# A change to a kernel

A Trainium2 kernel in raw Bass. Each change is traced through the code before it is run; then its result is given, and at the end why.

## The inputs

From the reference program:

~~~python
D_MODEL = 1024
BATCH = 1
SEQ = 512
DEPTH = 2
N_MIXERS = 2
N_GLA_LAYERS = (DEPTH + 1) // 2
N_SWA_LAYERS = DEPTH // 2
GLA_HEADS = 4
GLA_DK = D_MODEL // 2
GLA_DV = D_MODEL
GLA_HK = GLA_DK // GLA_HEADS
GLA_HV = GLA_DV // GLA_HEADS
GLA_GATE_RANK = 16
GLA_GATE_NORMALIZER = 16.0
GLA_CHUNK = 64
GLA_IN = 2 * GLA_DK + 2 * GLA_DV + GLA_GATE_RANK
SWA_HEAD_DIM = 64
SWA_Q_HEADS = D_MODEL // SWA_HEAD_DIM
SWA_GROUP = 8
SWA_KV_HEADS = SWA_Q_HEADS // SWA_GROUP
SWA_WINDOW = 128
SWA_BLOCK = SWA_WINDOW
SWA_IN = (SWA_Q_HEADS + 2 * SWA_KV_HEADS) * SWA_HEAD_DIM
D_FF = 4 * D_MODEL
NORM_EPS = 1e-6
POOL_WINDOWS = (2, 4, 8, 16)
POOL_GROUP = D_MODEL // 8
POOL_WIDTH = POOL_GROUP * len(POOL_WINDOWS)
SSM_D_INNER = D_MODEL
SSM_HEAD_DIM = 64
SSM_HEADS = SSM_D_INNER // SSM_HEAD_DIM
SSM_GROUPS = 2
SSM_STATE = 128
SSM_CONV = 4
SSM_CHUNK = 128
SSM_CONV_DIM = SSM_D_INNER + 2 * SSM_GROUPS * SSM_STATE
EVEN_IN = POOL_WIDTH + SSM_D_INNER + SSM_CONV_DIM + SSM_HEADS
def setup_inputs(seed=0):
    out = dict(first_inputs(seed))
    for name, value in second_inputs(seed + 1).items():
        if name != "x":
            out[name + "_2"] = value
    return out
def setup_inputs(seed=0):
    import zlib
    import numpy as np
    out = dict(_drawn_inputs(seed))
    spreads = {}
    factors = {'gla_b_gate_up': 8.0,
     'swa_sinks': 7.274,
     'pool_scale_2': 3.714,
     'conv_b_2': 8.0,
     'd_skip_2': 8.0,
     'ssm_norm_w_2': 4.522,
     'q_norm_w_2': 8.0,
     'kv_norm_w_2': 5.023,
     'fgate_b_2': 29.944}
    for name, (base, spread) in spreads.items():
        noise = np.random.default_rng([zlib.crc32(name.encode()), seed]).standard_normal(out[name].shape)
        drawn = base * np.exp(spread * noise) if base else spread * noise
        out[name] = __import__('jax').numpy.asarray(drawn.astype(out[name].dtype))
    for name, factor in factors.items():
        out[name] = (out[name] * factor).astype(out[name].dtype)
    return out
~~~

## The kernel

This version passes the check below. Parts that the changes do not touch are left out, as marked.

~~~python
import itertools
from contextlib import ExitStack
from dataclasses import dataclass
import numpy as np
import concourse.bass as bass
from concourse import mybir
F32 = mybir.dt.float32
F32R = mybir.dt.float32r
U32 = mybir.dt.uint32
BF16 = mybir.dt.bfloat16
ALU = mybir.AluOpType
ACT = mybir.ActivationFunctionType
# ... lines 13 to 26 left out
V_MIXPRE, V_MLPPRE, V_BQ, V_BK, V_BV, V_PSC, V_CW, V_CB, V_SN, V_QN, V_KN = 0, 16, 32, 40, 41, 42, 46, 94, 106, 114, 118
# ... lines 28 to 45 left out
    half = 16
# ... lines 47 to 58 left out
        self.sem, self.n, self.at = sem, 0, {}
    def tick(self, *key, by=1):
        self.n += by
        if key:
            self.at[key] = self.n
        return by
    def name(self, *key):
        self.at[key] = self.n
# ... lines 67 to 69 left out
    def wait_ge(self, sig, *key):
        value = sig.n if not key else sig.at[key] if self.counted else sig.at.get(key, 0)
        if self.passed.get(sig, 0) < value:
            self.passed[sig] = value
            self.e.wait_ge(sig.sem, value)
# ... lines 75 to 80 left out
def program(nc, d, out):
    with ExitStack() as ctx:
# ... lines 83 to 201 left out
        sc = Sig(ctx.enter_context(nc.semaphore("scalar_done")))
        ve = Sig(ctx.enter_context(nc.semaphore("vector_done")))
# ... lines 204 to 212 left out
        BA, BB = [0, 1, 2, 3], [4, 5, 6, 7]
# ... lines 214 to 221 left out
        def vcol(c):
            return VC[:, c:c + 1]
# ... lines 224 to 251 left out
        def weight_hi(e, w, i):
# ... lines 253 to 258 left out
            e.activation(WH[:, s, 0:n], WS[:, s, 0:n], ACT.Copy).then_inc(hi.sem, hi.tick(i))
# ... lines 260 to 323 left out
                    q.then_inc(mm.sem, mm.tick("used", i0 + kc))
                yield HEAD - 1
            k1 = nk - tail
            for kc in range(k0, k1):
                w.wait_ge(lo, i0 + kc)
                for half in range(2):
                    for at in ready(kc, half):
                        w.wait_ge(*at)
                n = count(kc)
                turns = [(kc, m) for m in range(n)]
                if late and kc < 2:
                    turns = ([(0, 0), (0, 1)], [(1, 0), (1, 1), (0, 2), (0, 3), (1, 2), (1, 3)])[kc]
                for k, m in turns:
                    if k == 0 and held.get(banks[m]):
                        w.wait_ge(*held[banks[m]])
                    q = three(k, m)
                    if k == nk - 1:
                        q.then_inc(mm.sem, mm.tick("done", name, m))
                    elif m == n - 1:
                        q.then_inc(mm.sem, mm.tick("used", i0 + k))
                if kc == nk - 1:
                    mm.name("used", i0 + kc)
                yield kc
            for m in range(count(k1) if tail else 0):
                for kc in range(k1, nk):
                    w.wait_ge(lo, i0 + kc)
                    for half in range(2):
                        for at in ready(kc, half):
                            w.wait_ge(*at)
                    if kc == 0 and held.get(banks[m]):
                        w.wait_ge(*held[banks[m]])
                    q = three(kc, m)
                    if kc == nk - 1:
                        q.then_inc(mm.sem, mm.tick("done", name, m))
                    elif m == count(kc) - 1:
                        q.then_inc(mm.sem, mm.tick("used", i0 + kc))
                yield "bank", m
            if tail:
                mm.name("used", i0 + nk - 1)
        def narrow(e, w, name, src, b, xs, ready, held):
            if name not in first:
                first[name] = i = len(stream)
                rows = src[:, :].rearrange("(k p) c -> p k c", p=P)
                stream.append([(0, 384, rows[:, :, 3072:3088], 0), (0, 384, rows[:, :, 3056:3088], 16),
                               (384, 80, src[0:P, 0:80])])
                beside.add(i)
            i = first[name]
            w.wait_ge(lo, i)
            w.wait_ge(*held[b])
            for kc in range(8):
                for half in range(2):
                    for at in ready(kc, half):
                        w.wait_ge(*at)
                for x in xs[kc]:
                    q = e.matmul(PS[b][:, :], WH[:, i % NS, 48 * kc:48 * kc + P], x, start=kc == 0 and x is xs[0][0],
                                 stop=kc == 7 and x is xs[7][1])
            q.then_inc(mm.sem, mm.tick("done", name, 0))
            mm.name("used", i)
        def run(steps):
            for _ in steps:
                pass
        def pe_feat(e, w, name, src, toks, half, banks, held, tiles=False):
            order = [(j, c, t) for j in range(4) for c in range(2) for t in range(2)]
            if tiles:
                order = [(j, c, t) for t in range(2) for j in range(3) for c in range(2)] + order[12:]
            for j, c, t in order:
                b = banks[j]
                if (c, t) == (0, 0) and held.get(b):
                    w.wait_ge(*held[b])
                w.wait_ge(*toks(2 * half + t), j // 2)
                q = e.transpose(PS[b][:, (2 * c + t) * P:(2 * c + t + 1) * P], src(2 * half + t, 2 * j + c), IDENT)
                if (c, t) == (1, 1):
                    q.then_inc(mm.sem, mm.tick("feat", name, half, j))
                    held[b] = (ve, "feat", name, half, 2 * j + 1)
        def act_feat(e, w, name, half, banks, gain, free, js=range(4)):
            hs = slice(256 * half, 256 * half + 256)
            for j in js:
                p = PS[banks[j]]
                w.wait_ge(mm, "feat", name, half, j)
                for at in free:
# ... lines 404 to 420 stand in the diff
                    e.tensor_tensor(AL[:, 2 * j:2 * j + 2, hs], p[:, :].rearrange("p (c n) -> p c n", c=2),
                                    AH[:, 2 * j:2 * j + 2, hs].bitcast(F32), ALU.subtract).then_inc(
                                        ve.sem, ve.tick("feat", name, half, 2 * j))
                    ve.name("feat", name, half, 2 * j + 1)
# ... lines 425 to 435 stand in the diff
        def dve_norm_mid(e, w, name, t):
            w.wait_ge(sc, "sq", name, t)
            e.tensor_scalar(stc(6, t), stc(5, t), 1.0 / D, 1e-6, ALU.mult, ALU.add).then_inc(
                ve.sem, ve.tick("ms", name, t))
        def pool_norm_mid(e, w, name, t):
            w.wait_ge(ve, "ms", name, t)
            e.tensor_tensor(stc(7, t), stc(6, t), CK[:, C_PW:C_PW + 1], ALU.pow).then_inc(
                po.sem, po.tick("rstd", name, t))
        def dve_norm_out(e, w, name, t):
            w.wait_ge(po, "rstd", name, t)
            for z in range(2) if t == 3 else [0]:
                c = slice(512 * z, 512 * z + 512) if t == 3 else slice(0, D)
                e.tensor_scalar(Y[:, t, c], X[:, t, c], stc(7, t), None, ALU.mult).then_inc(
                    ve.sem, ve.tick("hn", name, t, z))
            ve.name("hn", name, t, 1)
            ve.name("hn", name, t)
        def pe_rms_close(e, w, name, wsrc, nk, xs, ready, held, evict="sum", head=None, fill=None):
            for kc in gemm(e, w, name + ".0", "T", wsrc(0), nk, xs, BB, ready, held, head=head, late=fill is not None):
                if fill is not None:
                    fill(kc)
            for t in range(NT):
                held[BB[t]] = (ve, evict, name, t, 0)
            run(gemm(e, w, name + ".1", "T", wsrc(1), nk, xs, BA, ready, held, tail=TAIL))
            for t in range(NT):
                held[BA[t]] = (ve, evict, name, t, 1)
        def act_put(e, w, name, t, cg, b, other):
            if other is None:
                w.wait_ge(mm, "done", f"{name}.{cg}", t)
                w.wait_ge(sc)
                e.activation(JUNK[:, 0:512], PS[b][:, :], ACT.Square, accum_out=stc(cg, t)).then_inc(
                    sc.sem, sc.tick("psq", name, t, cg))
            else:
                w.wait_ge(ve, "sum", name, t, cg)
                w.wait_ge(sc)
                q = TB[:, t // 2, (t % 2) * 512:(t % 2) * 512 + 512]
                e.activation(JUNK[:, 0:512], q, ACT.Square, accum_out=stc(cg, t)).then_inc(
                    sc.sem, sc.tick("psq", name, t, cg))
        def dve_put(e, w, name, t, cg, b, other, w_row, wtok, part="both"):
            o, wr = Y[:, t, cg * 512:(cg + 1) * 512], w_row[:, cg * 512:(cg + 1) * 512]
            if other is None:
                w.wait_ge(sc, "psq", name, t, cg)
                w.wait_ge(*wtok)
                e.tensor_tensor(o, PS[b][:, :], wr, ALU.mult).then_inc(ve.sem, ve.tick("put", name, t, cg))
                return
            q = TB[:, t // 2, (t % 2) * 512:(t % 2) * 512 + 512]
            if part != "gain":
                ap, at = other(t, cg)
                w.wait_ge(mm, "done", f"{name}.{cg}", t)
                w.wait_ge(*at)
                if cg:
                    w.wait_ge(sc, "psq", name, t, 0)
                e.tensor_tensor(q, PS[b][:, :], ap, ALU.add).then_inc(ve.sem, ve.tick("sum", name, t, cg))
            if part == "sum":
                return
            w.wait_ge(ve, "sum", name, t, cg)
            w.wait_ge(*wtok)
            e.tensor_tensor(o, q, wr, ALU.mult).then_inc(ve.sem, ve.tick("put", name, t, cg))
        def dve_mean0(e, w, name, t):
            w.wait_ge(sc, "psq", name, t, 0)
            e.tensor_scalar(stc(2, t), stc(0, t), 1.0 / D, 1e-6, ALU.mult, ALU.add).then_inc(
                ve.sem, ve.tick("mean0", name, t))
        def dve_mean1(e, w, name, t):
            w.wait_ge(sc, "psq", name, t, 1)
            w.wait_ge(ve, "mean0", name, t)
            e.scalar_tensor_tensor(stc(3, t), stc(1, t), 1.0 / D, stc(2, t), ALU.mult, ALU.add).then_inc(
                ve.sem, ve.tick("mean", name, t))
        def pool_rstd(e, w, name, t):
            w.wait_ge(ve, "mean", name, t)
            e.tensor_tensor(stc(4, t), stc(3, t), CK[:, C_PW:C_PW + 1], ALU.pow).then_inc(
                po.sem, po.tick("prstd", name, t))
        def dve_add(e, w, name, t, by_halves=False):
            w.wait_ge(po, "prstd", name, t)
            w.wait_ge(ve, "put", name, t, 1)
            for z in range(2) if by_halves else [0]:
                c = slice(512 * z, 512 * z + 512) if by_halves else slice(0, D)
                e.scalar_tensor_tensor(X[:, t, c], Y[:, t, c], stc(4, t), X[:, t, c], ALU.mult, ALU.add).then_inc(
                    ve.sem, ve.tick("x", name, t, z))
            ve.name("x", name, t, 1)
            ve.name("x", name, t)
        def act_rms_close(e, w, name, nk, other, gain, normed, free, head=None):
# ... lines 516 to 532 left out
            if other is None:
                act_put(e, w, name, 3, 1, BA[3], other)
                act_feat(e, w, name, 0, BA, gain, free, [0])
            else:
                run(late)
                act_feat(e, w, name, 0, BA, gain, free, [0])
                act_put(e, w, name, 3, 1, BA[3], other)
            act_feat(e, w, name, 0, BA, gain, free, [1])
            next(late, None)
            sumsq(2)
            act_feat(e, w, name, 0, BA, gain, free, [2])
            sumsq(3)
            run(late)
            act_feat(e, w, name, 0, BA, gain, free, [3])
        def dve_rms_close(e, w, name, other, w_row, wtok, gain, normed, free, head=None):
# ... lines 548 to 567 left out
            if other is None:
                fit(3)
                dve_add(e, w, name, 2)
                dve_feat(e, w, name, 0, BA, gain, free, [0, 1])
# ... lines 572 to 574 left out
                dve_feat(e, w, name, 0, BA, gain, free, [2])
# ... lines 576 to 578 left out
            else:
                dve_put(e, w, name, 3, 1, BA[3], other, w_row, wtok, "sum")
                dve_add(e, w, name, 2)
                dve_put(e, w, name, 3, 1, BA[3], other, w_row, wtok, "gain")
                dve_mean1(e, w, name, 3)
                dve_feat(e, w, name, 0, BA, gain, free, [0])
# ... lines 585 to 587 left out
                dve_feat(e, w, name, 0, BA, gain, free, [1])
# ... lines 589 to 591 left out
                dve_feat(e, w, name, 0, BA, gain, free, [2])
            if normed:
                dve_norm_out(e, w, name, 3)
            dve_feat(e, w, name, 0, BA, gain, free, [3])
# ... lines 596 to 621 left out
        def dve_ln_put(e, w, name, t, cg, b, scale):
            o = X[:, t, cg * 512:(cg + 1) * 512]
            w.wait_ge(mm, "done", f"{name}.{cg}", t)
            if scale == 1.0:
                w.wait_ge(ve, "part", name, t, cg)
            e.scalar_tensor_tensor(o, o, scale, PS[b][:, :], ALU.mult, ALU.add).then_inc(
# ... lines 628 to 685 left out
        def dve_ln_close(e, w, name, b0, b1, scale, g, b_, gtok, free, last=False):
# ... lines 687 to 689 left out
            for t in range(NT):
                dve_ln_put(e, w, name, t, 0, b0[t], scale)
            for t in range(3):
                if t:
                    dve_ln_out(e, w, name, t - 1, b_)
                dve_ln_put(e, w, name, t, 1, b1[t], scale)
                dve_ln_var(e, w, name, t)
                dve_ln_centre(e, w, name, t, g, gtok)
            dve_ln_put(e, w, name, 3, 1, b1[3], scale)
            dve_ln_var(e, w, name, 3)
            if not last:
                dve_feat(e, w, name, 0, b1, None, free, range(2))
            dve_ln_out(e, w, name, 2, b_)
            dve_ln_centre(e, w, name, 3, g, gtok)
            if not last:
                dve_feat(e, w, name, 0, b1, None, free, [2])
            dve_ln_out(e, w, name, 3, b_)
            if not last:
                dve_feat(e, w, name, 0, b1, None, free, [3])
        def act_ln_close(e, w, name, nk, b1, free, last=False):
# ... lines 710 to 719 left out
            else:
# ... lines 721 to 723 left out
                e.activation(X[:, 2, :], X[:, 2, :], ACT.Copy, scale=ST[:, 78:79]).then_inc(
# ... lines 725 to 769 left out
        def act_mlp(e, w, name, gain, normed, head):
            for half in range(2):
# ... lines 772 to 788 left out
                if half:
                    act_rms_close(e, w, name, 16, mlp_part(name), gain, normed, [(mm, "done", name + ".1", 3)])
                    return
                for cg in range(2):
                    b = BA if cg else BB
                    run(weight_steps(weight_hi, e, w, f"{name}.dn{cg}", 16))
                    for t in range(NT):
                        w.wait_ge(mm, "done", f"{name}.dn{cg}", t)
                        e.activation(Y[:, t, cg * 512:(cg + 1) * 512], PS[b[t]][:, :], ACT.Copy).then_inc(
# ... lines 798 to 800 left out
        def dve_mlp(e, w, name, w_row, wtok, gain, normed, head):
# ... lines 802 to 814 left out
            dve_rms_close(e, w, name, mlp_part(name), w_row, wtok, gain, normed, [(mm, "done", name + ".1", 3)])
# ... lines 816 to 850 left out
        def act_ffn(e, w, name, o, head, gains, last):
            sets = itertools.cycle(ffn_banks(o))
            for part, (g0, g1) in enumerate(FFN):
                for g in range(g0, g1):
# ... lines 855 to 860 left out
                    for m in range(2):
# ... lines 862 to 870 left out
                        e.activation(HH[:, j, :], HT[:, k, :], ACT.Copy).then_inc(sc.sem, sc.tick("hid", name, n))
# ... lines 872 to 945 left out
        def pe_gla(e, w, held):
            def first_half():
# ... lines 948 to 952 left out
                for t in range(2):
                    w.wait_ge(ve if t else sc, "hn", "n0", t)
                    for j in range(4):
                        for c in range(2):
                            q = e.transpose(PS[BA[j]][:, (2 * c + t) * P:(2 * c + t + 1) * P], y_tile(t, 2 * j + c), IDENT)
                        if t:
                            q.then_inc(mm.sem, mm.tick("feat", "n0", 0, j))
                            held[BA[j]] = (ve, "feat", "n0", 0, 2 * j + 1)
            def second_half():
                pe_feat(e, w, "n0", y_tile, lambda t: (ve, "hn", "n0", t), 1, BA, held)
# ... lines 963 to 966 left out
            run(gemm(e, w, "gla.q", "F", cols(gw, 0, 512), 8, AHL, gA, feats("n0"), held, head=second_half))
            for h in range(4):
                held[gA[h]] = (ve, "q", h)
            narrow(e, w, "gla.r", gw, gB[0], AHL, feats("n0"), held)
# ... lines 971 to 980 left out
            for kc in gemm(e, w, "gla.k", "F", cols(gw, 512, 512), 8, AHL, gC, feats("n0"), held):
# ... lines 982 to 995 left out
            for kc in gemm(e, w, "gla.v0", "T", cols(gw, 1024, 512), 8, AHL, gA, feats("n0"), held):
# ... lines 997 to 1008 left out
            for kc in gemm(e, w, "gla.v1", "T", cols(gw, 1536, 512), 8, AHL, gB, feats("n0"), held):
# ... lines 1010 to 1051 left out
            for kc in gemm(e, w, "gla.g0", "T", cols(gw, 2048, 512), 8, AHL, gA, feats("n0"), held, tail=1):
# ... lines 1053 to 1059 left out
            for kc in gemm(e, w, "gla.g1", "T", cols(gw, 2560, 512), 8, AHL, gA, feats("n0"), held, tail=2):
# ... lines 1061 to 1076 left out
        def act_gla(e, w):
# ... lines 1078 to 1082 left out
            act_sumsq(e, w, "n0", 0)
            w.wait_ge(ld["x1"], 0)
            w.wait_ge(sc)
            e.activation(JUNK[:, 0:512], X[:, 1, 512:D], ACT.Square, accum_out=stc(5, 1)).then_inc(
                sc.sem, sc.tick("sq", "n0", 1))
            w.wait_ge(po, "rstd", "n0", 0)
            e.activation(Y[:, 0, :], X[:, 0, :], ACT.Copy, scale=stc(7, 0)).then_inc(sc.sem, sc.tick("hn", "n0", 0))
            for i in range(2):
                weight_hi(e, w, i)
            act_feat(e, w, "n0", 0, BA, V_MIXPRE, [], range(2))
# ... lines 1093 to 1095 left out
            act_sumsq(e, w, "n0", 3)
            for i in range(4, 6):
                weight_hi(e, w, i)
                act_feat(e, w, "n0", 0, BA, V_MIXPRE, [], [i - 2])
            act_feat(e, w, "n0", 1, BA, V_MIXPRE, [])
            run(weight_steps(weight_hi, e, w, "gla.q", 8))
            w.wait_ge(ld["const"], 0)
            e.activation(MB[:, 0:2 * P], SWAM, ACT.Copy).then_inc(sc.sem, sc.tick())
            w.wait_ge(ld["ident"], 0)
            e.activation(MB[:, 2 * P:3 * P], IDENT, ACT.Copy).then_inc(sc.sem, sc.tick("masks"))
            load(e, "gains0", (GB[:, 0, :], row(d["ln_mix_post"][0], D)), (GB[:, 1, :], row(d["ln_mlp_post"][0], D)))
            w.wait_ge(ld["gate_up"], 0)
            e.activation(gWG[:, :], gE[2], ACT.Copy).then_inc(sc.sem, sc.tick("gate_up"))
# ... lines 1109 to 1111 left out
            e.activation(gRK[0:16, :], PS[gB[0]][0:16, :], ACT.Copy).then_inc(sc.sem, sc.tick("rank"))
            w.wait_ge(sc, "rank")
            e.activation(gRK[64:80, :], gRK[0:16, :].bitcast(F32), ACT.Copy).then_inc(sc.sem, sc.tick("rank_again"))
            for kc in weight_steps(weight_hi, e, w, "gla.k", 8):
# ... lines 1116 to 1119 left out
                elif kc == 5:
                    for t in range(NT):
                        w.wait_ge(sc, "abs", t)
                        e.activation(gLN[:, t, :], gLN[:, t, :], ACT.Exp, scale=-1.0).then_inc(sc.sem, sc.tick("exp", t))
                elif kc == 6:
                    for t in range(NT):
                        w.wait_ge(sc, "exp", t)
                        e.activation(gLN[:, t, :], gLN[:, t, :], ACT.Ln, bias=1.0).then_inc(sc.sem, sc.tick("ln", t))
            for h in range(4):
                w.wait_ge(mm, "done", "gla.k", h)
                e.activation(gK[:, h, :], PS[gC[h]][:, :], ACT.Copy).then_inc(sc.sem, sc.tick("k", h))
            def decays(h):
                b, j = gB[h], [g_slot(h, k) for k in range(3)]
                w.wait_ge(mm, "cum", h)
                w.wait_ge(*g_slot_free(h, 0))
                e.activation(gE[j[0]], PS[b][:, :], ACT.Exp, scale=1.0 / 16).then_inc(sc.sem, sc.tick("dec", h))
                w.wait_ge(*g_slot_free(h, 1))
                e.activation(gE[j[1]], PS[b][:, :], ACT.Exp, scale=-1.0 / 16).then_inc(sc.sem, sc.tick("inv", h))
                w.wait_ge(ve, "last", h)
                e.activation(gBL[:, 1, h, :], gBL[:, 0, h, :], ACT.Exp, scale=1.0 / 16).then_inc(sc.sem, sc.tick("chunkdec", h))
                w.wait_ge(ve, "tocome", h)
                e.activation(gE[j[2]], gE[j[2]], ACT.Exp, scale=1.0 / 16).then_inc(sc.sem, sc.tick("end", h))
            for kc in weight_steps(weight_hi, e, w, "gla.v0", 8):
                if kc in DECAY_STEP:
                    decays(DECAY_STEP[kc])
            def values(cg, banks):
                for t in range(NT):
                    w.wait_ge(mm, "done", f"gla.v{cg}", t)
                    e.activation(Y[:, t, cg * 512:(cg + 1) * 512], PS[banks[t]][:, :], ACT.Copy).then_inc(
                        sc.sem, sc.tick("v", t, cg))
            values(0, gA)
            run(weight_steps(weight_hi, e, w, "gla.v1", 8))
            values(1, gB)
            w.wait_ge(sc)
            e.activation(JUNK[:, 0:16], JUNK[:, 0:16], ACT.Silu).then_inc(sc.sem, sc.tick())
            def squares(t):
                w.wait_ge(mm, "gout", t)
                for h in range(4):
                    w.wait_ge(sc)
                    e.activation(JUNK[:, 0:256], PS[gOUT[h]][:, (h % 2) * 256:(h % 2) * 256 + 256], ACT.Square,
                                 accum_out=ST[:, 80 + h:81 + h]).then_inc(sc.sem, sc.tick("gsq", t))
            def gate(t, cg):
                w.wait_ge(mm, "done", f"gla.g{cg}", t)
                e.activation(gG[:, t, cg * 512:(cg + 1) * 512], PS[gA[t]][:, :], ACT.Silu).then_inc(
                    sc.sem, sc.tick("gate", t, cg))
            for kc in weight_steps(weight_hi, e, w, "gla.g0", 7):
                if kc in (2, 5):
                    squares(kc // 4)
            for t in range(NT):
                gate(t, 0)
            run(weight_steps(weight_hi, e, w, "gla.g0", 8, 7))
            for kc in weight_steps(weight_hi, e, w, "gla.g1", 6):
                if kc in (2, 5):
                    squares(2 + kc // 4)
            for t in range(NT):
                gate(t, 1)
            act_feat(e, w, "gla.o", 0, gD, None, [(mm, "done", "gla.g1", 3)], range(2))
            run(weight_steps(weight_hi, e, w, "gla.g1", 8, 6))
            act_feat(e, w, "gla.o", 0, gD, None, [], range(2, 4))
            act_rms_close(e, w, "gla.out", 8, None, V_MLPPRE, True, [(mm, "done", "gla.out.1", 3)],
                          head=lambda: act_feat(e, w, "gla.o", 1, gD, None, []))
        def dve_gla(e, w):
            dve_norm_mid(e, w, "n0", 0)
            w.wait_ge(ld["x1"], 0)
            e.scalar_tensor_tensor(Y[:, 2, 0:512], X[:, 1, 0:512], 1.0, X[:, 1, 0:512], ALU.mult, ALU.mult,
                                   accum_out=stc(0, 1)).then_inc(ve.sem, ve.tick("sq1"))
            w.wait_ge(ve, "sq1")
            e.tensor_scalar(stc(2, 1), stc(0, 1), 1.0 / D, 1e-6, ALU.mult, ALU.add).then_inc(ve.sem, ve.tick("ms1"))
            w.wait_ge(sc, "sq", "n0", 1)
            w.wait_ge(ve, "ms1")
            e.scalar_tensor_tensor(stc(6, 1), stc(5, 1), 1.0 / D, stc(2, 1), ALU.mult, ALU.add).then_inc(
                ve.sem, ve.tick("ms", "n0", 1))
            w.wait_ge(mm, "vecs")
            e.tensor_copy(VC[:, :], PS[BB[0]][:, 0:NV]).then_inc(ve.sem, ve.tick("vecs"))
            dve_norm_out(e, w, "n0", 1)
            w.wait_ge(ld["x2"], 0)
            e.scalar_tensor_tensor(Y[:, 2, :], X[:, 2, :], 1.0, X[:, 2, :], ALU.mult, ALU.mult,
                                   accum_out=stc(5, 2)).then_inc(ve.sem, ve.tick("sq2"))
            w.wait_ge(ve, "sq2")
            e.tensor_scalar(stc(6, 2), stc(5, 2), 1.0 / D, 1e-6, ALU.mult, ALU.add).then_inc(
                ve.sem, ve.tick("ms", "n0", 2))
# ... lines 1201 to 1208 stand in the diff
            w.wait_ge(ld["rows"], 0)
            e.tensor_scalar(NSINK[:, :], ROWS[:, R_SINK:R_SINK + 16], -1.0, None, ALU.mult).then_inc(
                ve.sem, ve.tick("nsink"))
            for h in range(4):
                w.wait_ge(mm, "done", "gla.q", h)
                e.tensor_scalar(outer(gQX, h), halves(PS[gA[h]][:, :]), 128.0 ** -0.5, None, ALU.mult).then_inc(
                    ve.sem, ve.tick("q", h))
            w.wait_ge(sc, "gate_up")
            e.tensor_tensor(gWG[64:80, :], gE[2][64:80, :], gWG[64:80, :].bitcast(F32), ALU.subtract).then_inc(
                ve.sem, ve.tick("gate_up"))
            w.wait_ge(mm, "done", "gla.r", 0)
            w.wait_ge(po, "rank0")
            e.tensor_copy(gRK[96:112, :], PS[gB[0]][32:48, :]).then_inc(ve.sem, ve.tick())
            w.wait_ge(sc, "rank")
            e.tensor_tensor(gRK[32:48, :], PS[gB[0]][0:16, :], gRK[0:16, :].bitcast(F32), ALU.subtract).then_inc(
                ve.sem, ve.tick("rank"))
            for t in range(NT):
                w.wait_ge(mm, "gate", t)
                e.tensor_tensor(gLA[:, t, :], PS[gA[t]][:, :], ROWS[:, R_BG:R_BG + 512], ALU.add).then_inc(
                    ve.sem, ve.tick("gate", t))
            for t in range(NT):
                w.wait_ge(sc, "ln", t)
                e.scalar_tensor_tensor(gLA[:, t, :], gLA[:, t, :], 0.0, gLN[:, t, :], ALU.min, ALU.subtract).then_inc(
                    ve.sem, ve.tick("loga", t))
            for h in range(4):
                b3, j = PS[gB[h]][:, :].rearrange("p (n c) -> p n c", c=64), [g_slot(h, k) for k in range(3)]
                w.wait_ge(sc, "inv", h)
                e.tensor_copy(gBL[:, 0, h, :], b3[:, :, 63]).then_inc(ve.sem, ve.tick("last", h))
                w.wait_ge(ve, "last", h)
                w.wait_ge(*g_slot_free(h, 2))
                e.tensor_tensor(gE[j[2]].rearrange("p (n c) -> p n c", c=64),
                                gBL[:, 0, h, :].rearrange("p (n o) -> p n o", o=1).broadcast_to((P, 8, 64)), b3,
                                ALU.subtract).then_inc(ve.sem, ve.tick("tocome", h))
                w.wait_ge(sc, "k", h)
                w.wait_ge(ve, "loga", 3)
                e.tensor_tensor(outer(gKX, h), halves(gK[:, h, :]), halves(gE[j[1]]), ALU.mult).then_inc(
                    ve.sem, ve.tick("kinv", h))
                w.wait_ge(sc, "end", h)
                w.wait_ge(ve, "kinv", h)
                ka, kb = (halves(gK[:, h, :])[:, :, z, :] for z in range(2))
                ea, eb = (halves(gE[j[2]])[:, :, z, :] for z in range(2))
                e.tensor_tensor(gKX[:, h, :, 64:128], ka, ea, ALU.mult).then_inc(ve.sem, ve.tick("kcross", h))
                e.tensor_tensor(kb, kb, eb, ALU.mult).then_inc(ve.sem, ve.tick("kend", h))
                w.wait_ge(ve, "kcross", h)
                w.wait_ge(sc, "chunkdec", h)
                dec = gBL[:, 1, h, :].rearrange("p (t z) -> p t z", z=2)
                e.tensor_tensor(ka, gKX[:, h, :, 64:128], dec[:, :, 1:2].broadcast_to((P, NT, 64)), ALU.mult).then_inc(
                    ve.sem, ve.tick("kdec", h))
            dec = gBL[:, 1, :, :].rearrange("p h (t z) -> p h t z", z=2)
            e.tensor_tensor(gBL[:, 2, :, 0:4], dec[:, :, :, 0], dec[:, :, :, 1], ALU.mult).then_inc(ve.sem, ve.tick("tiledec"))
            for t in range(NT):
                w.wait_ge(mm, "kend", t)
                e.tensor_copy(gKE[:, t, :, :].rearrange("p h a -> p (h a)"), PS[gA[t]][:, :]).then_inc(
                    ve.sem, ve.tick("kendt", t))
            def scores(t):
                w.wait_ge(mm, "att", t)
                w.wait_ge(po, "zero")
                if t > 1:
                    w.wait_ge(mm, "gout", t - 2)
                e.copy_predicated(gAT[:, t % 2, :, :], tri_u, PS[gB[0]][:, :].rearrange("p (h c) -> p h c", h=4)).then_inc(
                    ve.sem, ve.tick("att", t))
            def state(t):
                for h in range(4):
                    o, pin = gS[:, h, :], PS[gB[1 + h // 2]][:, (h % 2) * 256:(h % 2) * 256 + 256]
                    w.wait_ge(mm, "state", t, h // 2)
                    if t == 0:
                        e.tensor_copy(o, pin).then_inc(ve.sem, ve.tick("state", t, h))
                        continue
                    w.wait_ge(ve, "tiledec")
                    w.wait_ge(ve, "state", t - 1, 3)
                    w.wait_ge(mm, "gout", t)
                    e.scalar_tensor_tensor(o, o, gBL[:, 2, h, t:t + 1], pin, ALU.mult, ALU.add).then_inc(
                        ve.sem, ve.tick("state", t, h))
            def mean_square(t):
                w.wait_ge(sc, "gsq", t)
                e.tensor_scalar(ST[:, 80:84], ST[:, 80:84], 1.0 / 256, 1e-6, ALU.mult, ALU.add).then_inc(
                    ve.sem, ve.tick("gms", t))
            def normed(t):
                w.wait_ge(po, "grstd", t)
                for h in range(4):
# ... lines 1289 to 1312 left out
            dve_feat(e, w, "gla.o", 0, gD, None, [(mm, "done", "gla.g1", 3)])
            dve_rms_close(e, w, "gla.out", None, GB[:, 0, :], (ld["gains0"], 0), V_MLPPRE, True,
                          [(mm, "done", "gla.out.1", 3)], head=lambda: dve_feat(e, w, "gla.o", 1, gD, None, []))
        def pool_gla(e, w):
            e.memset(gRK[:, :].bitcast(F32), 0.0).then_inc(po.sem, po.tick("rank0"))
            e.memset(gE[2], 0.0).then_inc(po.sem, po.tick("gate_up0"))
            for t in range(2):
                w.wait_ge(ld["ident"], 0)
                pool_norm_mid(e, w, "n0", t)
            for t in range(2, 4):
                pool_norm_mid(e, w, "n0", t)
            w.wait_ge(ve, "hn", "n0", 3)
# ... lines 1325 to 1354 left out
        class Group:
# ... lines 1356 to 1362 left out
            scale: float = 1.0
# ... lines 1364 to 1397 left out
        def pe_attention(e, w, A, held, steps, scores=True, rest=True):
            n, name = A.n, A.name
            for u in steps:
# ... lines 1401 to 1421 left out
                if not rest:
# ... lines 1423 to 1461 left out
        def act_attention(e, w, A, steps, exps=True, rest=True):
            n, name = A.n, A.name
            for u in steps:
                G = A.ends(u - 4)
                if G is not None and rest:
# ... lines 1467 to 1469 left out
                    e.activation(AH[:, G.c:G.c + 4, G.t * P:(G.t + 1) * P],
                                 PS[A.ob + G.i % 2][:, :].rearrange("p (c n) -> p c n", c=4), ACT.Copy).then_inc(
                                     sc.sem, sc.tick("put", name, G.i))
                v = u - 2
                if 0 <= v < n and rest:
                    for par in range(2):
# ... lines 1476 to 1481 left out
                        e.activation(o, PS[A.tb + par][:, 0:o.shape[1]], ACT.Copy).then_inc(
                            sc.sem, sc.tick("turned", name, v, par))
                if u < n and exps:
                    G, c, H = A.pairs[u]
                    W, gs, b = G.W, G.i % 3, A.sb + 2 * (u % 2)
                    for par in range(2):
# ... lines 1488 to 1491 left out
                        for i in range(H):
                            h = 2 * (c + i) + par
                            e.activation(S[:, i * W:(i + 1) * W], PS[b + par][:, i * W:(i + 1) * W], ACT.Exp,
                                         bias=SM[:, gs, 1, h:h + 1], scale=G.scale,
# ... lines 1496 to 1499 left out
        def dve_attention(e, w, A, steps, maxima=True, division=True, rest=True):
            n, name = A.n, A.name
            for u in steps:
                if u < n and maxima:
# ... lines 1504 to 1513 left out
                    if G.sink is not None:
# ... lines 1515 to 1517 left out
                        e.scalar_tensor_tensor(A.stats(u, 1), A.stats(u, 0), -G.scale, NSINK[:, hl], ALU.mult,
# ... lines 1519 to 1523 left out
                def copied(v):
                    if 0 <= v < n and rest and A.copier(v, 1) is ve:
# ... lines 1526 to 1549 left out
                if G is not None and rest:
# ... lines 1551 to 1564 left out
        def swa_group(t, kv):
# ... lines 1566 to 1573 left out
            return Group(t, 4 * kv, W, W, score, lambda h, kb: sV[:, k0 + kb, kv * 64:kv * 64 + 64], scale=0.125, sink=8 * kv, shared=True)
# ... lines 1575 to 1579 left out
        def pe_swa(e, w, held):
# ... lines 1581 to 1595 left out
            for kc in gemm(e, w, "swa.q1", "F", cols(sw, 512, 512), 8, AHL, BA, feats("mlp0"), held, tail=4, late=True):
# ... lines 1597 to 1600 left out
                elif kc == ("bank", 0):
                    held[BA[0]] = (ve, "swa.q", 4)
                    pe_attention(e, w, SWA, held, [2], rest=False)
                elif kc == ("bank", 2):
                    held[BA[1]] = (ve, "swa.q", 5)
                    pe_attention(e, w, SWA, held, [2], scores=False)
                    pe_attention(e, w, SWA, held, [3], rest=False)
# ... lines 1608 to 1616 left out
        def act_swa(e, w):
            act_feat(e, w, "mlp0", 1, BA, V_MIXPRE + 8, [])
# ... lines 1619 to 1639 left out
            e.activation(sVF, PS[BA[3]][:, :], ACT.Identity, bias=vcol(V_BV)).then_inc(sc.sem, sc.tick("swa.vf"))
# ... lines 1641 to 1645 left out
            act_attention(e, w, SWA, [2], rest=False)
# ... lines 1647 to 1650 left out
            act_attention(e, w, SWA, [3], rest=False)
# ... lines 1652 to 1660 left out
        def dve_swa(e, w):
            dve_feat(e, w, "mlp0", 1, BA, V_MIXPRE + 8, [])
# ... lines 1663 to 1682 left out
            dve_attention(e, w, SWA, [2], division=False, rest=False)
# ... lines 1684 to 1686 left out
            dve_attention(e, w, SWA, [3], maxima=False, rest=False)
            q_rest(1, [2])
            dve_attention(e, w, SWA, [3], division=False, rest=False)
# ... lines 1690 to 1703 left out
        def act_log1p(e, w, name, z, t1, u, ln):
# ... lines 1705 to 1707 left out
            e.activation(t1, t1, ACT.Exp, scale=-1.0).then_inc(sc.sem, sc.tick(name, "exp"))
            w.wait_ge(ve, name, "rest")
            e.activation(ln, u, ACT.Ln).then_inc(sc.sem, sc.tick(name, "ln"))
        def dve_log1p(e, w, name, t1, u, dd, ln):
# ... lines 1712 to 1716 left out
            e.tensor_tensor(dd, t1, dd, ALU.subtract).then_inc(ve.sem, ve.tick(name, "rest"))
# ... lines 1718 to 1740 left out
        def even_ready(kc, half):
            return [(ve, "mix", kc)] if kc < 4 else [(ve, "feat", "ssm", half, kc - 4)]
# ... lines 1743 to 1914 left out
        def act_even(e, w):
# ... lines 1916 to 1920 left out
            def pool_mix(g):
                w.wait_ge(mm, "mix", g)
                e.activation(ePH[:, g, :], PS[eA[g]][:, :], ACT.Copy, scale=vcol(V_PSC + g)).then_inc(
                    sc.sem, sc.tick("mix", g))
            def u_out(g):
# ... lines 1926 to 1928 left out
                e.activation(eSUM[0][:, 16:528], PS[eA[g]][:, :], ACT.Copy).then_inc(sc.sem, sc.tick("u", g))
# ... lines 1930 to 1941 left out
            def taps(c):
# ... lines 1943 to 1947 left out
                e.activation(eCV[:, c % 4, :], PS[conv_bank(c)][:, :], ACT.Identity, bias=vcol(V_CB + c),
                             scale=vcol(V_CW + 36 + c)).then_inc(sc.sem, sc.tick("tap", c))
# ... lines 1950 to 1957 left out
            e.activation(eAR[:, :], CK[0:96, 0:T], ACT.Copy, scale=0.0).then_inc(sc.sem, sc.tick("rows0"))
# ... lines 1959 to 2002 left out
            for kc in weight_steps(weight_hi, e, w, "ev.z1", 6):
                if kc == 1:
                    w.wait_ge(mm, "rows")
                    w.wait_ge(sc, "rows0")
                    e.activation(eAR[0:16, :], PS[eA[3]][0:16, :], ACT.Copy).then_inc(sc.sem, sc.tick("rows"))
                elif kc == 3:
                    for g in range(2):
                        w.wait_ge(mm, "cb", g)
                        e.activation(eCB[:, g, :, :].rearrange("p t n -> p (t n)"), PS[eA[g]][:, :], ACT.Copy).then_inc(
# ... lines 2012 to 2036 left out
        def dve_even(e, w):
            for t in range(NT):
                e.tensor_copy(MB[:, (3 + t) * P:(4 + t) * P], NEGM).then_inc(ve.sem, ve.tick("negm"))
            dve_feat(e, w, "mlp1", 1, BA, None, [])
# ... lines 2041 to 2059 left out
            def pool_mix(g):
                w.wait_ge(sc, "mix", g)
                e.scalar_tensor_tensor(ePL[:, g, :], PS[eA[g]][:, :], vcol(V_PSC + g), ePH[:, g, :].bitcast(F32), ALU.mult,
# ... lines 2063 to 2071 left out
            def taps(c):
                acc, p = eCV[:, c % 4, :], PS[conv_bank(c)]
                w.wait_ge(sc, "tap", c)
                for j in range(1, 4):
                    e.scalar_tensor_tensor(acc[:, j:T], p[:, 0:T - j], vcol(V_CW + 12 * (3 - j) + c), acc[:, j:T], ALU.mult,
# ... lines 2077 to 2199 left out
            for half in (1, 0):
                dve_feat(e, w, "ssm", half, eB, V_SN, [(mm, "y", 15)])
# ... lines 2202 to 2282 left out
        def pe_odd(e, w, held):
# ... lines 2284 to 2373 left out
            for kc in gemm(e, w, "odd.nope", "F", uq(0, 64), 4, AHL[0:4], oB2, lat(0), held, tail=2):
                if kc == ("bank", 0):
                    pe_attention(e, w, ODD, held, [2], rest=False)
# ... lines 2377 to 2385 left out
        def act_odd(e, w):
# ... lines 2387 to 2392 left out
            for kc in weight_steps(weight_hi, e, w, "odd.c", 8):
                if kc == 5:
                    w.wait_ge(mm, "f")
                    e.activation(oFR[:, :], CK[0:96, 0:T], ACT.Copy, scale=0.0).then_inc(sc.sem, sc.tick("frow0"))
                elif kc == 6:
                    w.wait_ge(mm, "frow")
                    w.wait_ge(sc, "frow0")
                    e.activation(oFR[0:8, :], PS[oB2[1]][0:8, :], ACT.Copy, scale=-1.0).then_inc(sc.sem, sc.tick("frow"))
# ... lines 2401 to 2411 left out
            for m in range(4):
                w.wait_ge(mm, "done", "odd.k", m)
                e.activation(oK[:, m, :], PS[oB2[m]][:, :], ACT.Copy).then_inc(sc.sem, sc.tick("ok", m))
            for kc in weight_steps(weight_hi, e, w, "odd.v", 8):
                if kc in LAT:
                    c, b = LAT[kc]
                    w.wait_ge(mm, "lat", c)
                    e.activation(AH[:, c, :], PS[b][:, :], ACT.Copy, scale=vcol(V_QN + c if c < 4 else V_KN + c - 4)).then_inc(
                        sc.sem, sc.tick("latf", c))
            for t in range(NT):
                w.wait_ge(mm, "done", "odd.v", t)
                e.activation(oV[:, t, :], PS[oB1[t]][:, :], ACT.Copy).then_inc(sc.sem, sc.tick("ov", t))
# ... lines 2424 to 2427 left out
            for m in range(2):
                w.wait_ge(mm, "done", "odd.rope", m)
                e.activation(oQR[:, m, :], PS[oB2[2 + m]][:, :], ACT.Copy, scale=96.0 ** -0.5).then_inc(
# ... lines 2431 to 2433 left out
            for t in range(NT):
                w.wait_ge(mm, "done", "odd.mv", t)
                e.activation(oMV[:, t, :], PS[oBK[t]][:, :], ACT.Copy).then_inc(sc.sem, sc.tick("mv", t))
            def nope(m):
                w.wait_ge(mm, "done", "odd.nope", m)
                for z in range(2):
                    e.activation(oMQ[0:64, 2 * m + z, :], PS[oB2[m]][64 * z:64 * z + 64, :], ACT.Copy,
                                 scale=96.0 ** -0.5).then_inc(sc.sem, sc.tick("nope", m))
# ... lines 2442 to 2446 left out
            act_attention(e, w, ODD, [2], rest=False)
# ... lines 2448 to 2454 left out
        def dve_odd(e, w):
            dve_feat(e, w, "ffn0", 1, BB, None, [])
# ... lines 2457 to 2494 left out
            for c, b in LAT.values():
                w.wait_ge(sc, "latf", c)
                e.scalar_tensor_tensor(AL[:, c, :], PS[b][:, :], vcol(V_QN + c if c < 4 else V_KN + c - 4),
# ... lines 2498 to 2512 left out
            dve_attention(e, w, ODD, [2], division=False, rest=False)
# ... lines 2514 to 2570 left out
        def scalar(e, w):
# ... lines 2572 to 2575 left out
            act_mlp(e, w, "mlp0", V_MIXPRE + 8, True, lambda: act_feat(e, w, "gla.out", 1, BA, V_MLPPRE, []))
# ... lines 2577 to 2586 left out
        def vector(e, w):
            dve_gla(e, w)
            dve_mlp(e, w, "mlp0", GB[:, 1, :], (ld["gains0"], 0), V_MIXPRE + 8, True,
                    lambda: dve_feat(e, w, "gla.out", 1, BA, V_MLPPRE, []))
            dve_swa(e, w)
            dve_mlp(e, w, "mlp1", GB[:, 1, :], (ld["gains1"], 0), None, False,
                    lambda: dve_feat(e, w, "swa.out", 1, BA, V_MLPPRE + 8, []))
            dve_even(e, w)
            dve_ffn(e, w, "ffn0", 0, lambda: dve_feat(e, w, "ev.out", 1, BA, None, []), (ld["ln_ffn0"], 0), False)
            dve_odd(e, w)
            dve_ffn(e, w, "ffn1", 1, lambda: dve_feat(e, w, "odd.out", 1, BB, None, []), (ld["ln_ffn1"], 0), True)
# ... lines 2598 to 2631 left out
        for engine in (tensor, scalar, vector, gpsimd, sync):
# ... lines 2633 to 2682 left out
~~~

## The check

Each version is built for the chip and then run in the instruction-level simulator with its race detector on. The run must end, and the outputs must be finite and agree with the reference within bounds. A version can fail by a data race, a semaphore race, a deadlock, NaN or inf, wrong values, a read of memory that it has not written, or a refusal by the build. The simulator fills memory that was never written with NaN and refuses most reads of bytes that still belong to an earlier tile.

## Change 1, to the kernel above

~~~diff
--- before.py
+++ after.py
@@ -404,17 +404,18 @@
                     w.wait_ge(*at)
                 if gain is None:
                     e.activation(AH[:, 2 * j:2 * j + 2, hs], p[:, :].rearrange("p (c n) -> p c n", c=2),
-                                 ACT.Copy).then_inc(sc.sem, sc.tick("feat", name, half, j))
+                                 ACT.Copy).then_inc(sc.sem, sc.tick("feat", name, half, 2 * j))
+                    sc.name("feat", name, half, 2 * j + 1)
                 else:
                     w.wait_ge(ve, "vecs")
                     for c in range(2):
                         e.activation(AH[:, 2 * j + c, hs], p[:, 256 * c:256 * c + 256], ACT.Copy,
-                                     scale=vcol(gain + 2 * j + c)).then_inc(sc.sem, sc.tick("feat", name, half, j))
+                                     scale=vcol(gain + 2 * j + c)).then_inc(sc.sem, sc.tick("feat", name, half, 2 * j + c))
         def dve_feat(e, w, name, half, banks, gain, free, js=range(4)):
             hs = slice(256 * half, 256 * half + 256)
             for j in js:
                 p = PS[banks[j]]
-                w.wait_ge(sc, "feat", name, half, j)
+                w.wait_ge(sc, "feat", name, half, 2 * j)
                 for at in free:
                     w.wait_ge(*at)
                 if gain is None:
@@ -425,11 +426,12 @@
                 else:
                     for c in range(2):
                         k = 2 * j + c
+                        w.wait_ge(sc, "feat", name, half, k)
                         e.scalar_tensor_tensor(AL[:, k, hs], p[:, 256 * c:256 * c + 256], vcol(gain + k),
                                                AH[:, k, hs].bitcast(F32), ALU.mult, ALU.subtract).then_inc(
                                                    ve.sem, ve.tick("feat", name, half, k))
         def feats(name):
-            return lambda kc, half, rest=True: [(ve, "feat", name, half, kc) if rest else (sc, "feat", name, half, kc // 2)]
+            return lambda kc, half, rest=True: [(ve if rest else sc, "feat", name, half, kc)]
         def act_sumsq(e, w, name, t):
             w.wait_ge(sc)
             e.activation(JUNK[:, :], X[:, t, :], ACT.Square, accum_out=stc(5, t)).then_inc(sc.sem, sc.tick("sq", name, t))
@@ -1201,8 +1203,9 @@
             dve_feat(e, w, "n0", 0, BA, V_MIXPRE, [], range(2))
             dve_norm_out(e, w, "n0", 2)
             dve_norm_mid(e, w, "n0", 3)
+            dve_feat(e, w, "n0", 0, BA, V_MIXPRE, [], [2])
             dve_norm_out(e, w, "n0", 3)
-            dve_feat(e, w, "n0", 0, BA, V_MIXPRE, [], range(2, 4))
+            dve_feat(e, w, "n0", 0, BA, V_MIXPRE, [], [3])
             dve_feat(e, w, "n0", 1, BA, V_MIXPRE, [])
             e.tensor_tensor(PAIR[:, :], CK[0:96, C_ID:C_ID + 16], CK[0:96, C_ID + 32:C_ID + 48], ALU.add).then_inc(
                 ve.sem, ve.tick("pair"))
~~~

### Trace

1. Hunks in order.
 - Hunk 1a, `act_feat` with `gain is None`: one activation per j still covers both 256-column halves. Its tick moves from key j to 2j, and `sc.name` gives 2j+1 the same value.
 - Hunk 1b, `act_feat` with a gain: two activations per j, each now under its own key 2j+c. Before, both ticked under key j.
 - Hunk 1c, `dve_feat`: the wait at the top of each j moves from `sc` key j to key 2j.
 - Hunk 2a, `dve_feat` with a gain: adds `w.wait_ge(sc, "feat", name, half, k)` inside the c loop.
 - Hunk 2b, `feats`: with `rest` false the key is kc, not kc // 2.
 - Hunk 3, `dve_gla`: `dve_feat` j=2 of "n0" half 0 moves ahead of `dve_norm_out(…, 3)`; j=3 stays after it.
 The buffers touched include AH, AL, the PSUM banks `banks[j]`, and the semaphores of `sc` and `ve`.

2. Hunk 1a by numbers. Suppose sc.n is 20 at j=0. The tick makes it 21, `at[feat,…,0]` = 21, and `name` sets key 1 to 21. At j=3 the keys are 6 and 7, both at 24. `dve_feat` waits on keys 0, 2, 4, 6, so each wait is met by the single activation of its bank. That activation reads all 512 columns, and DVE starts after it completes. For `gain is None` the order between ACT and DVE on the bank is what it was.

3. Hunk 1b by numbers, "n0" half 0, gain V_MIXPRE. Suppose sc.n is 30 before j=0. The activation on `p[:, 0:256]` raises it to 31 (key 0), and the one on `p[:, 256:512]` to 32 (key 1). Before the change both ticks used key 0, and since `self.at[key] = self.n` keeps the last, the key held 32. DVE's old wait therefore covered both reads of the bank. The new keys hold 31 and 32 separately, and for j=3 they are 37 (key 6) and 38 (key 7).

4. Hunks 1c and 2a on the DVE side. For j=0, `w.wait_ge(sc, "feat", name, half, 2 * j)` asks for 31. The c=0 wait asks for 31 again and is dropped by `passed`. Then `scalar_tensor_tensor` reads `p[:, 0:256]` and AH[:, 0, hs]. The wait for 32 comes only before c=1. Is the data correct? AH[:, 0, hs] was written by the activation whose completion makes 31, so the subtraction reads a finished AH. AH[:, 1, hs] is covered by 32. No read of AH is early.

5. Is the bank safe as well? `p = PS[banks[j]]` is one [128, 512] fp32 tile, 2048 bytes per partition, which is one PSUM bank. Columns 0:256 and 256:512 are both in it, on all 128 partitions and so in all four quadrants. After 31, ACT's next instruction is the c=1 read of `p[:, 256:512]`, with nothing between the two activations. DVE is released by the same 31 to read `p[:, 0:256]`. Neither waits for the other: ACT's c=1 has no wait on `ve` feat, and DVE's c=0 has no wait on 32. The Trainium skill's PSUM page says that two different engines in one bank × quadrant at once raise `PSUM_COLLISION`. It names ScalarE-read with VectorE-read explicitly, at disjoint columns too, and reports colliding reads returning wrong data.

6. Could an unrelated wait close this pair? The `free` list is `[]` for "n0" and carries only `mm` marks elsewhere, for example `(mm, "done", "gla.out.1", 3)`. Those order PE before DVE, not ACT's second read before DVE. In "n0", `dve_norm_mid(…, 3)` waits for `sc` "sq" of t=3. ACT issues `act_sumsq(e, w, "n0", 3)` after j=0,1 but before j=2,3, so it says nothing for banks BA[2] and BA[3]. It also comes after `dve_feat` range(2) on DVE. For half 1 the DVE calls run j=0 to 3 with only the feat waits, and ACT runs `act_feat(e, w, "n0", 1, BA, V_MIXPRE, [])` likewise. Nothing printed orders the pair there.

7. Do other printed places overlap ACT and DVE reads in one bank × quadrant?
 - `dve_put` without `other` waits for "psq" before reading PS[b].
 - In `dve_gla`, `w.wait_ge(sc, "inv", h)` follows both of ACT's exponentials of the bank.
 - Rank code: `gRK[96:112]` is copied from partitions 32:48 without waiting for ACT, which reads 0:16. These are different quadrants. The read of 0:16 waits for "rank".
 - `taps` waits for "tap".
 The order is kept by bank × quadrant, so the pair in step 5 is new.

8. Hunk 2b. PE's reader of AH chunk kc with `rest` false waits for key kc, which is the completion of the activation that wrote AH[:, kc, hs]. With a gain this is exact; without one it equals the pair's value. With kc=5: key 5 exists, from j=2, c=1. PE's overwrite of the bank is held by `(ve, "feat", name, half, 2 * j + 1)`. DVE's c=1 waited for ACT's c=1, so both readers are finished. Are there users of the old key in the lines left out? They cannot be checked.

9. Hunk 3, as a possible cycle. DVE now waits for ACT's j=2 before writing Y[:, 3, :]. ACT reaches j=2 after `act_sumsq` of t=3 and `weight_hi(4)`. PE's mark for j=2 half 0 needs hn of t=0 and t=1 only. None of the printed waits needs "hn" of t=3, so the printed lines form no cycle; lines 1093 to 1095 are left out. The second half's transposes for t=3 may start at another time. X, Y and stc operands are unchanged.

10. Operand legality: no new instruction shape appears. The activations and the `scalar_tensor_tensor` keep one PSUM input and fp32 data. The build has nothing new to refuse.

11. Weighing. Values computed from AH and AL are the same, and the printed parts of the reordering close. What stays open is step 5: in every `act_feat`/`dve_feat` pair with a gain, ACT's read of columns 256:512 and DVE's read of columns 0:256 of the same bank are unordered. It occurs first at "n0" half 0, in BA[0]. The one uncertainty is whether the detector counts read against read, but the chip's rule does. The forecast is a PSUM bank conflict, reported as a data race.

Verdict before the run: it fails with a data race (chance of passing: 10 in 100).

### Result

The version failed with a data race.

~~~text
PsumBankConflict: PSUM bank conflict (core 0): DVE READ(PS0) and the earlier Activation READ(PS0) both use PSUM bank 0, partitions 0-31, and nothing orders them: the earlier instruction is Activation instruction #10 and engine DVE is only synchronized with Activation instructions through #9.
Prior Instruction I-12864 : ACT Activation out=[dt.float32r@AH_49_set+512:[[4096, 128], [1, 256]]] in=[dt.float32@PS0_set+256:[[512, 128], [1, 256]], 0, dt.float32@VC_55_set+1:[[120, 128], [1, 1]], 0] func=ActivationFunctionType.Copy  update:S[scalar_done]++1
Current Instruction I-16691 : DVE TensorScalarPtr wait:S[scalar_done]>=5 out=[dt.float32r@AL_50_set:[[4096, 128], [1, 256]]] in=[dt.float32@PS0_set:[[512, 128], [1, 256]], dt.float32@VC_55_set:[[120, 128], [1, 1]], dt.float32@AH_49_set:[[4096, 128], [1, 256]]] op0=AluOpType.mult reverse0=False op1=AluOpType.subtract reverse1=False apply_transpose=False is_tensor_scalar_addr=False is_scalar_tensor_tensor=True is_tensor_tensor_scan=False negate_second_output=False  update:S[vector_done]++1
~~~

## Trying a fix

Step 5 found this fault. Activation #10 is its c=1 read, `PS0_set+256`; the DVE read of `PS0_set` waits only for scalar_done>=5, which covers Activation through #9. The top wait in `dve_feat`, used by all gained calls, must name key `2 * j + 1`.

~~~diff
--- before.py
+++ after.py
@@ -416,5 +416,5 @@
             for j in js:
                 p = PS[banks[j]]
-                w.wait_ge(sc, "feat", name, half, 2 * j)
+                w.wait_ge(sc, "feat", name, half, 2 * j + 1)
                 for at in free:
                     w.wait_ge(*at)
~~~

Key `2 * j + 1` exists in both branches of `act_feat` and marks the last Activation read of the bank, so DVE starts after both reads. The inner wait becomes redundant. PE keeps the finer marks through `feats`, and hunk 3 stays. No tick is added and Activation waits for nothing new. The remaining risk is a left-out reader of the old keys, or a race or a cycle hidden behind the first fault. Chance of passing: 88 in 100.

The patched version passed the check.

The run confirms that the wait for key `2 * j + 1` cures the fault in the simulator; the patched version was not run on a chip. It gives up the overlap of DVE's c=0 read with Activation's c=1 read, and leaves the inner wait for `k` without effect. The finer keys in `feats` and the moved `dve_feat` stay, though no run tested either alone. The printed lines show no other place to mend.

## Why change 1 failed

By the Trainium skill's PSUM page, ACT and DVE may not read one bank × 32-partition quadrant unordered, even at disjoint columns. Before the change both ticks wrote key j, and `self.at[key] = self.n` kept the later value, which protected this read.

A chip would be exposed too (not run): the page measured this pair of reads raising `PSUM_COLLISION`, with mostly wrong data.

The trace in hindsight. The forecast was right, and by the real cause. Step 5 decided it.

One false number, in step 3: for "n0" half 0 it says "for j=3 they are 37 (key 6) and 38 (key 7)". `act_sumsq(e, w, "n0", 3)` ticks `sc` between j=1 and j=2, so from the supposed start of 30 they are at least 38 and 39. Nothing rested on this.

Step 11 also says too much with "in every `act_feat`/`dve_feat` pair with a gain". In the close of "mlp0", where `other` is given, ACT runs `act_feat` for j=0 before `act_put(e, w, name, 3, 1, BA[3], other)`, and `dve_mean1(e, w, name, 3)` waits for that "psq" mark before DVE's `dve_feat` for j=0, so that pair is ordered. The pair in the message has no such wait.

Step 9 is wrong as written in "None of the printed waits needs "hn" of t=3". PE's `second_half` waits for it through `pe_feat`, and `pool_gla` has `w.wait_ge(ve, "hn", "n0", 3)`. In the printed lines both come after what ACT's j=2 read needs from those engines, so they close no cycle, and the patched version, which keeps hunk 3, ran to the end.

Step 11's doubt whether the detector counts read against read is settled: it does. Steps 8 and 9 left unseen users and lines 1093 to 1095 open. The patched version keeps the new `feats` key and the moved `dve_feat`, and no fault shows there in the simulator.

To carry over. When one semaphore mark over several reads of a PSUM bank is split into a mark per read, check that every access of another engine to the same bank and 32-partition quadrant is still ordered against each of those reads, directly or through other waits. This holds even where its columns and its data are ready earlier and both sides only read.
